# A change to a kernel

A Trainium2 kernel in Tile. Each change is traced through the code before it is run; then its result is given, and at the end why.

## The inputs

From the reference program:

~~~python
D_MODEL = 1024
BATCH = 1
SEQ = 128
DEPTH = 1
DEC_BATCH = 1
DEC_SEQ = 1024
PAST_LEN = 128
GRID_W = 64
POOL_GROUPS = 4
POOL_GROUP_WIDTH = 128
POOL_WIDTH = POOL_GROUPS * POOL_GROUP_WIDTH
POOL_WINDOWS = (2, 4, 8, 16)
LRU_WIDTH = D_MODEL
LRU_HEADS = 16
LRU_HEAD_DIM = LRU_WIDTH // LRU_HEADS
CONV_WIDTH = 4
CONV_LEFT = 2
LRU_C = 8.0
N_EXPERTS = 16
EXPERT_FF = 2048
CAPACITY_FACTOR = 2
N_MOD = 6
IN_WIDTH = POOL_WIDTH + LRU_WIDTH + 2 * D_MODEL
EPS = 1e-6
kernel_name = 'hybrid_pool_rglru_ecmoe_diffusion_step'
_drawn_inputs = setup_inputs
def setup_inputs(seed: int = 0) -> dict:
    key = jax.random.key(seed)
    ks = jax.random.split(key, 32)
    f32 = jnp.float32
    D, P, R, H, Dh, E, F = D_MODEL, POOL_WIDTH, LRU_WIDTH, LRU_HEADS, LRU_HEAD_DIM, N_EXPERTS, EXPERT_FF
    def nrm(k, shape, s):
        return jax.random.normal(k, shape, f32) * s
    a0 = jax.random.uniform(ks[19], (DEPTH, 2, R), f32, 0.9, 0.999)
    return {
        'x_prompt': nrm(ks[0], (BATCH, SEQ, D), 1.0),
        'x_sample': nrm(ks[1], (DEC_BATCH, DEC_SEQ, D), 1.0),
        'state_lru': nrm(ks[2], (DEC_BATCH, DEPTH, 2, R), 0.5),
        'c': nrm(ks[3], (DEC_BATCH, D), 1.0),
        'c_ctx': nrm(ks[4], (D,), 1.0),
        'norm1_g': 1.0 + nrm(ks[5], (DEPTH, D), 0.02),
        'norm2_g': 1.0 + nrm(ks[6], (DEPTH, D), 0.02),
        'final_g': 1.0 + nrm(ks[7], (D,), 0.02),
        'w_mod': nrm(ks[8], (DEPTH, D, N_MOD * D), 0.5 * D ** -0.5),
        'b_mod': nrm(ks[9], (DEPTH, N_MOD * D), 0.02),
        'w_in': nrm(ks[10], (DEPTH, D, IN_WIDTH), D ** -0.5),
        'pool_w': nrm(ks[11], (DEPTH, POOL_GROUPS, POOL_GROUP_WIDTH, POOL_GROUP_WIDTH), POOL_GROUP_WIDTH ** -0.5),
        'pool_scale': 1.0 + nrm(ks[12], (DEPTH, P), 0.02),
        'conv_w': nrm(ks[13], (DEPTH, CONV_WIDTH, R), CONV_WIDTH ** -0.5),
        'conv_b': nrm(ks[14], (DEPTH, R), 0.02),
        'lru_wr': nrm(ks[15], (DEPTH, 2, H, Dh, Dh), Dh ** -0.5),
        'lru_br': nrm(ks[16], (DEPTH, 2, R), 0.02),
        'lru_wi': nrm(ks[17], (DEPTH, 2, H, Dh, Dh), Dh ** -0.5),
        'lru_bi': nrm(ks[18], (DEPTH, 2, R), 0.02),
        'lru_lambda': jnp.log(a0) - jnp.log1p(-a0),
        'w_br_pool': nrm(ks[20], (DEPTH, P, D), P ** -0.5),
        'w_br_lru': nrm(ks[21], (DEPTH, R, D), R ** -0.5),
        'w_out': nrm(ks[22], (DEPTH, D, D), D ** -0.5),
        'router_w': nrm(ks[23], (DEPTH, D, E), D ** -0.5),
        'exp_w1': nrm(ks[24], (DEPTH, E, D, F), D ** -0.5),
        'exp_w3': nrm(ks[25], (DEPTH, E, D, F), D ** -0.5),
        'exp_w2': nrm(ks[26], (DEPTH, E, F, D), F ** -0.5),
    }
def setup_inputs(seed=0):
    import zlib
    import numpy as np
    out = dict(_drawn_inputs(seed))
    spreads = {}
    factors = {'state_lru': 6.698,
     'norm1_g': 3.91,
     'norm2_g': 8.0,
     'final_g': 7.812,
     'pool_scale': 8.0,
     'lru_br': 8.0,
     'lru_bi': 7.358,
     'conv_b': 3.486}
    for name, (base, spread) in spreads.items():
        noise = np.random.default_rng([zlib.crc32(name.encode()), seed]).standard_normal(out[name].shape)
        drawn = base * np.exp(spread * noise) if base else spread * noise
        out[name] = jnp.asarray(drawn.astype(out[name].dtype))
    for name, factor in factors.items():
        out[name] = (out[name] * factor).astype(out[name].dtype)
    return out
~~~

## The kernel

This version passes the check below. Parts that the changes do not touch are left out, as marked.

~~~python
from contextlib import ExitStack
import concourse.bass as bass
import concourse.tile as tile
from concourse import mybir
from concourse._compat import with_exitstack
from concourse.masks import make_identity
F32 = mybir.dt.float32
F32R = mybir.dt.float32r
BF16 = mybir.dt.bfloat16
I32 = mybir.dt.int32
U32 = mybir.dt.uint32
AF = mybir.ActivationFunctionType
OP = mybir.AluOpType
# ... lines 14 to 16 left out
P = 128
D = 1024
KD = D // P
SP = 128
SL = 1024
T = SP + SL
NT = T // P
CH = 384
NCH = T // CH
PW = 512
KP = PW // P
E = 16
# ... lines 29 to 32 left out
S = CAP + PCAP
EPS = 1e-6
LW = 1161
LT = 1158
# ... lines 37 to 40 left out
def hybrid_step_kernel(ctx: ExitStack, tc: tile.TileContext, x_prompt, x_sample, state_lru, c, c_ctx,
# ... lines 42 to 45 left out
    V, A, G, PE, SY = nc.vector, nc.scalar, nc.gpsimd, nc.tensor, nc.sync
    def x_rows(i):
        return x_prompt[0] if i == 0 else x_sample[0, (i - 1) * P:i * P, :]
    const = ctx.enter_context(tc.tile_pool(name="const", bufs=1))
    dram = ctx.enter_context(tc.tile_pool(name="dram", bufs=1, space=DRAM))
    tpp = ctx.enter_context(tc.tile_pool(name="tpp", bufs=2, space=PSUM))
    ctx.enter_context(tc.manual_schedule())
    def tp_tile():
        return tpp.tile([P, 512], F32, name="tp")
    yh_d = dram.tile([KD, P, T], F32R, name="yh_d")
    yl_d = dram.tile([KD, P, T], F32R, name="yl_d")
    m_d = dram.tile([KD, P, T], F32, name="m_d")
    g2_d = dram.tile([KD, P, T], F32, name="g2_d")
    rows_d = dram.tile([8, D], F32, name="rows_d")
    hn_d = dram.tile([T, D], F32, name="hn_d")
    x3_d = dram.tile([SL, D], F32, name="x3_d")
    wstk = ExitStack()
    wp = wstk.enter_context(tc.tile_pool(name="wp", bufs=4, side="right"))
    p1 = ExitStack()
# ... lines 65 to 70 stand in the diff
        return bass.AP(tensor=ap.tensor, offset=ap.offset, ap=[[P, n], [1, P]])
    IA, ofs = {}, 0
    for nm, ap, n in (("c", c, 8), ("ctx", c_ctx, 8), ("n1", norm1_g, 8), ("n2", norm2_g, 8),
# ... lines 74 to 90 stand in the diff
        return col_a[:, IA[nm] + j:IA[nm] + j + 1]
    def cb(nm, j):
        return col_b[:, IB[nm] + j:IB[nm] + j + 1]
    lamc = col_a[:, IA["lam"]:IA["lam"] + 16]
    nk = const.tile([P, 16], F32, name="nk")
    pk = const.tile([P, 16], F32, name="pk")
    l_a = ini.tile([P, 16], F32, name="l_a")
    l_e = ini.tile([P, 16], F32, name="l_e")
    l_z = ini.tile([P, 16], F32, name="l_z")
    l_q = ini.tile([P, 16], F32, name="l_q")
    def softplus():
        A.activation(l_a, lamc, AF.Abs)
        A.activation(l_e, l_a, AF.Exp, scale=-1.0)
        V.tensor_scalar(l_z, l_e, 2.0, None, op0=OP.add)
        V.reciprocal(l_z, l_z)
        V.tensor_tensor(l_z, l_e, l_z, op=OP.mult)
        V.tensor_tensor(l_q, l_z, l_z, op=OP.mult)
        V.tensor_scalar(l_a, l_q, 1.0 / 17.0, 1.0 / 15.0, op0=OP.mult, op1=OP.add)
        for n in (13, 11, 9, 7, 5, 3, 1):
            V.tensor_tensor(l_a, l_a, l_q, op=OP.mult)
            V.tensor_scalar(l_a, l_a, 1.0 / n, None, op0=OP.add)
        V.tensor_tensor(l_a, l_a, l_z, op=OP.mult)
        V.tensor_scalar(l_e, lamc, -1.0, 0.0, op0=OP.mult, op1=OP.max)
        V.scalar_tensor_tensor(l_a, l_a, 2.0, l_e, op0=OP.mult, op1=OP.add)
        V.tensor_scalar(pk, l_a, 8.0, None, op0=OP.mult)
        V.tensor_scalar(nk, l_a, -8.0, None, op0=OP.mult)
    def rms(ss, tag, n):
# ... lines 118 to 120 left out
        def go(s, which=(0, 1)):
# ... lines 122 to 127 left out
            V.tensor_tensor(q[:, s], q[:, s], v[:, s], op=OP.mult)
            V.tensor_tensor(q[:, s], q[:, s], r[:, s], op=OP.add)
            V.tensor_scalar(q[:, s], q[:, s], 0.5, None, op0=OP.mult)
            V.reciprocal(r[:, s], q[:, s])
        return r, go
    modc = const.tile([P, 3, 2, 16], F32, name="modc")
    s1 = const.tile([P, 2, KD], F32, name="s1")
    modcol = const.tile([P, 8, KD], F32, name="modcol")
    st_c = const.tile([P, 2, KD], F32, name="st_c")
    ss1 = const.tile([P, NT], F32, name="ss1")
    ss2 = const.tile([P, NT], F32, name="ss2")
    ss3 = const.tile([P, NT], F32, name="ss3")
    rs1, go1 = rms(ss1, "a", NT)
    rs2, go2 = rms(ss2, "b", NT)
    rs3, go3 = rms(ss3, "c", NT)
    pa = ExitStack()
# ... lines 144 to 161 stand in the diff
        PE.matmul(out, whi, xlo, start=False, stop=False)
        PE.matmul(out, wlo, xhi, start=False, stop=last)
    hn_hi = big.tile([P, KD, T], F32R, name="hn_hi", tag="H1")
    hn_lo = big.tile([P, KD, T], F32R, name="hn_lo", tag="H2")
    wm = w_mod[0]
    pmod = ExitStack()
    mrp = pmod.enter_context(tc.tile_pool(name="mrp", bufs=1, side="right"))
    def mod_cols(g, a0, na, mrow):
        t = tp_tile()
        for a in range(na):
            PE.transpose(t[:, 4 * a:4 * a + 4], mrow[:, a * P:(a + 1) * P], ident[:4, :4])
        tv = t[:, :4 * na].rearrange("p (a r) -> p a r", r=4)
        bm = col_b[:, IB["bm"] + g * 16 + a0:IB["bm"] + g * 16 + a0 + na]
        mtmp = mrp.tile([P, na, 2], F32, name="mtmp", bufs=2)
        V.tensor_tensor(mtmp, tv[:, :, 0:2], bm[:, :, None].to_broadcast([P, na, 2]), op=OP.add)
        V.tensor_tensor(modc[:, g, :, a0:a0 + na].rearrange("p z a -> p a z"), tv[:, :, 2:4], mtmp, op=OP.add)
# ... lines 178 to 198 stand in the diff
            need.append((i, w[:, c0:c0 + P], KP if kind == "bp" else KD, P))
    raws, spl = {}, {}
    issued = [0]
# ... lines 202 to 209 stand in the diff
    def do_split(n):
# ... lines 211 to 219 stand in the diff
        for k in range(kt):
            mm3(a3[:, ch, :CH], hi[:, k, :], lo[:, k, :], xh[:, k, cs], xl[:, k, cs], k == 0, k == kt - 1)
            if hook is not None:
                hook(k)
    def dense(w, kt, xh, xl):
        a3 = acc_tile()
        for ch in range(NCH):
            dense_chunk(a3, w, kt, xh, xl, ch)
# ... lines 228 to 246 stand in the diff
    tpb = tp_tile()
    PE.transpose(tpb[:, :n_b], par_b[:n_b], ident[:n_b, :n_b])
    V.tensor_copy(col_b[:, :n_b], tpb[:, :n_b])
# ... lines 250 to 346 stand in the diff
    sgp = psg.enter_context(tc.tile_pool(name="sgp", bufs=2))
    lw = ExitStack()
    lp = lw.enter_context(tc.tile_pool(name="lp", bufs=1))
    vpad = lp.tile([P, LW], F32, name="vpad")
    for a, b in ((0, 2), (LL, LL + 2), (1156, LW)):
        G.memset(vpad[:, a:b], 0.0)
    graw = lp.tile([P, 4, P], F32, name="graw")
    G.memset(graw, 0.0)
    LR = {}
    def load_gates(j):
        for m, w in enumerate((lru_wr, lru_wi)):
            for h in range(2):
                SY.dma_start(graw[h * 64:(h + 1) * 64, 2 * m:2 * m + 2, h * 64:(h + 1) * 64],
                             w[0, :, 2 * j + h].rearrange("z d e -> d z e"))
    def v_evac(a3):
        A.copy(vpad[:, 2:2 + SP], a3[:, 0, :SP])
        A.copy(vpad[:, 132:132 + 256], a3[:, 0, SP:CH])
        A.copy(vpad[:, 388:388 + 768].rearrange("p (a b) -> p a b", a=2), a3[:, 1:3, :CH])
    def conv(j):
        vc = lp.tile([P, LT], F32, name="vc", bufs=2)
        V.tensor_scalar(vc, vpad[:, 2:2 + LT], ca("cw", 16 + j), ca("cb", j), op0=OP.mult, op1=OP.add)
        for k, o in ((0, 0), (1, 1), (3, 3)):
            V.scalar_tensor_tensor(vc, vpad[:, o:o + LT], ca("cw", 8 * k + j), vc, op0=OP.mult, op1=OP.add)
        vhi = lp.tile([P, LT], F32R, name="vhi")
        vlo = lp.tile([P, LT], F32R, name="vlo")
        V.tensor_copy(vhi, vc)
        G.tensor_tensor(vlo, vc, vhi.bitcast(F32), op=OP.subtract)
        ghi = lp.tile([P, 4, P], F32R, name="ghi")
        glo = lp.tile([P, 4, P], F32R, name="glo")
        V.tensor_copy(ghi, graw)
        V.tensor_tensor(glo, graw, ghi.bitcast(F32), op=OP.subtract)
        if j + 1 < KD:
            load_gates(j + 1)
        LR[j] = (vc, vhi, vlo, ghi, glo)
    def gates(j):
        vc, vhi, vlo, ghi, glo = LR[j]
        gt = []
        for m in range(4):
            a3 = acc_tile()
            for ch in range(3):
                cs = slice(ch * 386, (ch + 1) * 386)
                mm3(a3[:, ch, :386], ghi[:, m, :], glo[:, m, :], vhi[:, cs], vlo[:, cs], True, True)
            r = lp.tile([P, LT], F32, name="gate", bufs=5)
# ... lines 390 to 395 stand in the diff
            A.activation(t, gt[z], AF.Tanh, scale=pk[:, 8 * z + j:8 * z + j + 1])
            tt.append(t)
        for z in range(2):
            A.activation(gt[z], gt[z], AF.Exp, scale=nk[:, 8 * z + j:8 * z + j + 1])
            q = lp.tile([P, LT], F32, name="lq", bufs=1)
            A.activation(q, gt[z], AF.Square)
            V.scalar_tensor_tensor(tt[z], q, 1.0, tt[z], op0=OP.add, op1=OP.mult)
        for z in range(2):
            G.tensor_tensor(gt[2 + z], gt[2 + z], vc, op=OP.mult)
        for z in range(2):
            A.activation(tt[z], tt[z], AF.Sqrt)
            V.tensor_tensor(gt[2 + z], gt[2 + z], tt[z], op=OP.mult)
        LR[j] = (gt, tt)
    def scans(j):
        gt, tt = LR.pop(j)
        for z in range(2):
            for n, (a, b) in enumerate(((0, SP), (LL, LL + SL))):
                init = 0.0 if n == 0 else cb("state", 8 * z + j)
                o, aa, uu = (t[:, a:b] for t in (tt[z], gt[z], gt[2 + z]))
                if z:
                    o, aa, uu = o[:, ::-1], aa[:, ::-1], uu[:, ::-1]
                V.tensor_tensor_scan(o, aa, uu, init, op0=OP.mult, op1=OP.add)
        V.tensor_copy(st_c[:, 0, j:j + 1], tt[0][:, SP - 1:SP])
        V.tensor_copy(st_c[:, 1, j:j + 1], tt[1][:, 0:1])
        yh = lp.tile([P, T], F32R, name="yh", tag="lq", bufs=1)
        yl = lp.tile([P, T], F32R, name="yl", tag="gate", bufs=5)
        for a, b, o in ((0, SP, 0), (LL, LL + SL, SP)):
            n = b - a
            V.tensor_tensor(tt[0][:, a:b], tt[0][:, a:b], tt[1][:, a:b], op=OP.add)
            V.tensor_copy(yh[:, o:o + n], tt[0][:, a:b])
            G.tensor_tensor(yl[:, o:o + n], tt[0][:, a:b], yh[:, o:o + n].bitcast(F32), op=OP.subtract)
        G.dma_start(yh_d[j], yh)
        G.dma_start(yl_d[j], yl)
# ... lines 429 to 432 left out
    PADT = PADL + 144
    pool_sb = {}
    def pool_setup():
        dp = pdp.enter_context(tc.tile_pool(name="dp", bufs=1, reuse_waits="tile"))
        pool_sb["dp"] = dp
        yp = dp.tile([P, 2, KP, T], F32R, name="yp", tag="D")
        pool_sb["yh"], pool_sb["yl"] = yp[:, 0], yp[:, 1]
        pp = pool_sb["pool"] = ppk.enter_context(tc.tile_pool(name="pp", bufs=1, reuse_waits="tile"))
        pool_sb["pad"] = ppad = pp.tile([P, PADT], F32, name="ppad")
# ... lines 442 to 447 stand in the diff
                for q in range(w // 2):
# ... lines 449 to 460 stand in the diff
        pro = ppad[:, PADL + 8:PADL + 8 + SP]
        A.copy(pro, a3[:, 0, :SP])
        A.copy(lat[:, 0:4], a3[:, 0, SP:CH].rearrange("p (r c) -> p r c", c=GW))
        for q in range(2):
            A.copy(lat[:, 4 + 6 * q:10 + 6 * q], a3[:, 1 + q, :CH].rearrange("p (r c) -> p r c", c=GW))
        cur, a, b = ppad, 0, PADT
        bufs = [pp.tile([P, PADT], F32, name=f"pw{i}") for i in range(2)]
        for n in range(g + 1):
            nx = bufs[n % 2]
            l, r = (1, 0) if n == 0 else (1 << (n - 1), 1 << (n - 1))
            V.tensor_tensor(nx[:, a + l:b - r], cur[:, a:b - r - l], cur[:, a + l + r:b], op=OP.add)
            cur, a, b = nx, a + l, b - r
        pl = bufs[(g + 1) % 2][:, :T]
        cl = cur[:, :PADL].rearrange("p (r c) -> p r c", c=80)[:, :, 8:8 + GW]
        cp = cur[:, PADL + 8:PADL + 8 + SP]
        pll = pl[:, SP:].rearrange("p (r c) -> p r c", c=GW)
        icb = pool_sb["icl"][:, g, None, :].to_broadcast([P, 16, GW])
        V.tensor_tensor(pll, cl, icb, op=OP.mult)
# ... lines 479 to 484 stand in the diff
        V.tensor_tensor(plo, pl, ph.bitcast(F32), op=OP.subtract)
        pool_sb[g] = (pl, ph, plo)
    def pool_mm(g):
        pl, ph, plo = pool_sb[g]
        a3 = acc_tile()
        for ch in range(NCH):
            cs = slice(ch * CH, (ch + 1) * CH)
            mm3(a3[:, ch, :CH], pool_sb["pwh"][:, g, :], pool_sb["pwl"][:, g, :], ph[:, cs], plo[:, cs], True, True)
        A.activation(pl.rearrange("p (a b) -> p a b", a=3), a3[:, :, :CH], AF.Copy, scale=cb("ps", g))
        V.tensor_copy(pool_sb["yh"][:, g, :], pl)
        G.tensor_tensor(pool_sb["yl"][:, g, :], pl, pool_sb["yh"][:, g, :].bitcast(F32), op=OP.subtract)
    mod_ps = {}
    def mod_block(q, h, w):
        t = mod_ps.setdefault(q, tp_tile() if h == 0 else None)
        hi, lo = w
        for k in range(4):
            kk = 4 * h + k
            PE.matmul(t[:, :256], cond[:, kk, :], hi[:, k, :], start=kk == 0, stop=False)
            PE.matmul(t[:, :256], cond[:, kk, :], lo[:, k, :], start=False, stop=kk == KD - 1)
        if h:
            mrow = mrp.tile([4, 256], F32, name="mrow", bufs=2)
            A.copy(mrow, t[:4, :256])
            later.append([5, lambda: mod_cols(1 + q // 8, 2 * (q % 8), 2, mrow)])
    def mod_rows():
        for z in range(2):
            V.tensor_copy(modcol[:, z, :], modc[:, 1, z, :8])
            V.scalar_tensor_tensor(modcol[:, 2 + z, :], modc[:, 2, z, :8], 1.0, col_a[:, IA["n2"]:IA["n2"] + KD],
# ... lines 512 to 522 stand in the diff
        return g
    g1s = {}
    late = []
# ... lines 526 to 542 stand in the diff
            d[0] -= 1
            if d[0] <= 0:
# ... lines 545 to 560 stand in the diff
            a3 = dense(w, KP, pool_sb["yh"], pool_sb["yl"])
        elif kind == "bl":
            a3 = acc_tile()
            hi, lo = w
            for ch in range(NCH):
                cs = slice(ch * CH, (ch + 1) * CH)
                for k in range(KD):
                    PE.matmul(a3[:, ch, :CH], hi[:, k, :], y_hi[:, k, cs], start=k == 0, stop=False)
                    PE.matmul(a3[:, ch, :CH], lo[:, k, :], y_hi[:, k, cs], start=False, stop=False)
            for ch in range(NCH):
                cs = slice(ch * CH, (ch + 1) * CH)
                for k in range(KD):
                    PE.matmul(a3[:, ch, :CH], hi[:, k, :], y_lo[:, k, cs], start=False, stop=k == KD - 1)
        else:
            a3 = dense(w, KD, hn_hi, hn_lo)
        for f in late:
            f()
# ... lines 578 to 603 stand in the diff
            G.dma_start(m_d[j], g1s.pop(j))
        else:
            g = sgp.tile([P, T], F32, name="sg")
            m = sgp.tile([P, T], F32, name="sg")
            G.dma_start(g, g2_d[j])
# ... lines 609 to 622 stand in the diff
    pw = ExitStack()
    acc2 = pw.enter_context(tc.tile_pool(name="acc2", bufs=6, space=PSUM))
# ... lines 625 to 642 stand in the diff
    x2p = route.tile([P, D], F32, name="x2p")
    lg = route.tile([P, NT, E], F32, name="lg")
    pgv = route.tile([P, 2], F32, name="pgv")
    pgf = route.tile([P, 2], F32, name="pgf")
    pgi = route.tile([P, 2], I32, name="pgi")
    lgv = route.tile([P, E], F32, name="lgv")
    lgi = route.tile([P, E], I32, name="lgi")
    lgn = route.tile([P, E], I32, name="lgn")
    mx = route.tile([P, NT], F32, name="mx")
# ... lines 652 to 654 left out
    G.iota(iof, pattern=[[1, P]], base=1, channel_multiplier=0, allow_small_or_imprecise_dtypes=True)
    sp = ctx.enter_context(tc.tile_pool(name="sp", bufs=1, side="right"))
# ... lines 657 to 661 left out
    gt = sp.tile([P, 8, E], BF16, name="gt")
    eq = sp.tile([P, 8, E], BF16, name="eq")
    sta = sp.tile([P, 8, E], F32, name="sta")
    stb = sp.tile([P, 8, E], F32, name="stb")
    for n in range(15):
        for j in range(4):
            G.memset(bits[:, n, j:j + 1], j << (28 - 2 * n))
    G.memset(th, 0.0)
    G.memset(met, 1.0)
    prk = ExitStack()
# ... lines 672 to 696 stand in the diff
        ps = acc2.tile([P, 512], F32, name="a2")
        ts = slice(i * P, (i + 1) * P)
        for k in range(KD):
            mm3_t(ps, mg_hi[:, k, ts], mg_lo[:, k, ts], wo_hi[:, k, hs], wo_lo[:, k, hs], k == 0, k == KD - 1)
            for f in mid if k == 3 else ():
                f()
        tmp = tk.tile([P, 512], F32, name="tmp", bufs=1)
        V.tensor_tensor(tmp, ps, g1r[z][:, hs], op=OP.mult)
        (G if z else V).tensor_tensor(x2s[i][:, hs], x2s[i][:, hs], tmp, op=OP.add)
    def mm3_t(out, xhi, xlo, whi, wlo, first, last):
        PE.matmul(out, xhi, whi, start=first, stop=False)
        PE.matmul(out, xlo, whi, start=False, stop=False)
        PE.matmul(out, xhi, wlo, start=False, stop=last)
# ... lines 710 to 716 left out
        A.activation(hns[i], x2s[i], AF.Square, accum_out=ss2[:, i:i + 1])
# ... lines 718 to 721 left out
        V.tensor_tensor(hn, hn, mrows[z][1], op=OP.add)
# ... lines 723 to 749 left out
        V.tensor_reduce(m, l, axis=AX.X, op=OP.max)
# ... lines 751 to 754 left out
        V.tensor_reduce(m, l, axis=AX.X, op=OP.add)
# ... lines 756 to 762 left out
    G.iota(iop, pattern=[[0, 1]], base=1, channel_multiplier=1, allow_small_or_imprecise_dtypes=True)
    V.tensor_scalar(tri, iof, iop, None, op0=OP.is_lt)
    upto = route.tile([P, P], BF16, name="upto")
    V.tensor_scalar(upto, iof, iop, None, op0=OP.is_ge)
# ... lines 767 to 778 left out
    def first_rank(i, a, b, c):
# ... lines 780 to 785 left out
        if a <= i < b:
            s = slice(i * P, (i + 1) * P)
            V.scalar_tensor_tensor(beat[:, s], arow[:, s], m, tri, op0=OP.is_equal, op1=OP.mult,
                                   accum_out=wins[:, i, 3:4])
# ... lines 790 to 836 left out
        for n, src in enumerate((pval, pixf)):
# ... lines 838 to 845 left out
        V.tensor_scalar(pgf, pgf, 1.0, None, op0=OP.add)
    later = []
# ... lines 848 to 907 left out
    raw, hl = {}, {}
    def load_chunk(n):
        if n < NC:
            r = ew.tile([P, 8, 256], F32, name="raw", bufs=RB)
# ... lines 912 to 915 left out
            hl[n] = (ew.tile([P, 8, 256], F32R, name="hi", bufs=HB), ew.tile([P, 8, 256], BF16, name="lo", bufs=HB))
            A.copy(hl[n][0], raw[n])
    def split_lo(n, m=6):
        if 0 <= n < NC:
            hi, lo = hl[n]
# ... lines 921 to 935 left out
    def x_fetch(src, idx, tag="xg"):
        xg = ew.tile([P, D], F32, name="xg", tag=tag, bufs=2 if tag == "rows" else 1)
        G.indirect_dma_start(out=xg, out_offset=None, in_=src,
                             in_offset=bass.IndirectOffsetOnAxis(ap=idx, axis=0))
# ... lines 940 to 958 left out
    V.tensor_reduce(rank, wins, axis=AX.X, op=OP.add)
    V.tensor_scalar(rank, rank, 1.0, None, op0=OP.add)
# ... lines 961 to 970 left out
    ep = pe.enter_context(tc.tile_pool(name="ep", bufs=1, reuse_waits="tile"))
# ... lines 972 to 990 left out
        V.tensor_tensor(gt, l8, tb, op=OP.is_gt)
        V.tensor_tensor(eq, l8, tb, op=OP.is_equal)
# ... lines 993 to 1004 left out
        V.scalar_tensor_tensor(stb, stb, float(CAP), stb, op0=OP.is_le, op1=OP.mult)
        V.tensor_tensor(slo, sta, stb, op=OP.add)
# ... lines 1007 to 1025 left out
    def x_parts(xf, eng=G):
# ... lines 1027 to 1033 left out
    def products(ws, x2, xb, first, last, step=None):
        for a, w, k0 in ws:
            for r in range(2):
                for k in range(8):
                    kk = k0 + k
# ... lines 1039 to 1042 left out
        for a, w, k0 in ws:
            for r in range(2):
                for k in range(8):
                    kk = k0 + k
# ... lines 1047 to 1061 left out
        G.indirect_dma_start(out=x3_d[:, :], out_offset=bass.IndirectOffsetOnAxis(ap=lgi[:, e:e + 1], axis=0),
                             in_=rows, in_offset=None, compute_op=OP.add)
    def finish_prompt(g):
# ... lines 1065 to 1070 left out
        for h in range(2):
            hs = slice(h * 512, (h + 1) * 512)
# ... lines 1073 to 1077 left out
        for h in range(2):
            hs = slice(h * 512, (h + 1) * 512)
# ... lines 1080 to 1090 left out
    for e in range(E):
# ... lines 1092 to 1095 left out
        for fb in range(4):
            hs = []
# ... lines 1098 to 1127 left out
            hf = ep.tile([P, 4, 2 * S], F32R, name=f"hh{fb}")
# ... lines 1129 to 1172 left out
    A.dma_start(fg, bass.AP(tensor=final_g.tensor, offset=final_g.offset, ap=[[0, P], [1, D]]))
# ... lines 1174 to 1178 left out
            x3s[i] = ew.tile([P, 8, 256], F32, name="raw", bufs=RB).rearrange("p a b -> p (a b)")[:, :D]
# ... lines 1180 to 1182 left out
            os[i] = ew.tile([P, 8, 256], F32R, name="hi", bufs=HB).rearrange("p a b -> p (a b)")[:, :D].bitcast(F32)
# ... lines 1184 to 1199 left out
def kernel(**inputs):
# ... lines 1201 to 1207 left out
    for name in _INS:
        a = _np.ascontiguousarray(inputs[name])
        arrays[f"in_{name}_dram"] = a
        args.append(nc.dram_tensor(f"in_{name}_dram", a.shape, _mybir.dt.from_np(a.dtype), kind="ExternalInput").ap())
    for i, (shape, dtype) in enumerate(_OUTS):
        dt = _mybir.dt.from_np(_np.dtype(dtype))
        args.append(nc.dram_tensor(f"out_{i}_dram", shape, dt, kind="ExternalOutput").ap())
# ... lines 1215 to 1218 left out
~~~

## The check

Each version is built for the chip and then run in the instruction-level simulator with its race detector on. The run must end, and the outputs must be finite and agree with the reference within bounds. A version can fail by a data race, a semaphore race, a deadlock, NaN or inf, wrong values, a read of memory that it has not written, or a refusal by the build. The simulator fills memory that was never written with NaN and refuses most reads of bytes that still belong to an earlier tile. Tile gives a tile its slot at its first write; tiles of one tag take their slots in the order in which the code first writes them, while other ready work may be reordered; a deadlock over slots is found when the kernel is built.

## Change 1, to the kernel above

~~~diff
--- before.py
+++ after.py
@@ -65,6 +65,8 @@
     big = p1.enter_context(tc.tile_pool(name="big", bufs=1))
     pst = ExitStack()
     ini = pst.enter_context(tc.tile_pool(name="ini", bufs=1))
+    ident = const.tile([P, P], F32, name="ident")
+    make_identity(nc, ident)
     par_a = ini.tile([P, P], F32, name="par_a")
     par_b = ini.tile([P, P], F32, name="par_b")
     def flat(ap, n):
@@ -74,17 +76,15 @@
                                      ("cw", conv_w, 32), ("cb", conv_b, 8), ("br", lru_br, 16),
                                      ("bi", lru_bi, 16), ("lam", lru_lambda, 16)):
         IA[nm] = ofs
-        A.dma_start(par_a[ofs:ofs + n], flat(ap, n))
+        (A if nm in ("c", "ctx", "n1", "n2") else G).dma_start(par_a[ofs:ofs + n], flat(ap, n))
         ofs += n
     n_a = ofs
     IB, ofs = {}, 0
     for nm, ap, n in (("state", state_lru, 16), ("bm", b_mod, 48), ("ps", pool_scale, 4)):
         IB[nm] = ofs
-        A.dma_start(par_b[ofs:ofs + n], flat(ap, n))
+        G.dma_start(par_b[ofs:ofs + n], flat(ap, n))
         ofs += n
     n_b = ofs
-    ident = const.tile([P, P], F32, name="ident")
-    make_identity(nc, ident)
     col_a = const.tile([P, P], F32, name="col_a")
     col_b = const.tile([P, P], F32, name="col_b")
     def ca(nm, j):
@@ -144,18 +144,19 @@
     acc = pa.enter_context(tc.tile_pool(name="acc", bufs=2, space=PSUM))
     def acc_tile():
         return acc.tile([P, 3, 512], F32, name="a3")
-    def split(raw):
-        hi = wp.tile([P, 1024], F32R, name="hi")
-        lo = wp.tile([P, 1024], F32R, name="lo")
+    def split(raw, to=None, eng=V):
+        hi, lo = to if to else [wp.tile([P, 1024], F32R, name=n) for n in ("hi", "lo")]
         sh = list(raw.shape[1:])
         h, l = hi, lo
         if len(sh) == 2:
             h = hi[:, :sh[0] * sh[1]].rearrange("p (a b) -> p a b", a=sh[0])
             l = lo[:, :sh[0] * sh[1]].rearrange("p (a b) -> p a b", a=sh[0])
         A.copy(h, raw)
-        V.tensor_tensor(l, raw, h.bitcast(F32), op=OP.subtract)
+        eng.tensor_tensor(l, raw, h.bitcast(F32), op=OP.subtract)
         return h, l
-    def raw_tile():
+    def raw_tile(i=None):
+        if i is not None and i < HEAD and i % 6 < 3:
+            return xsp.tile([P, 1024], F32, name="araw", bufs=3)
         return wp.tile([P, 1024], F32, name="raw", bufs=3)
     def mm3(out, whi, wlo, xhi, xlo, first, last):
         PE.matmul(out, whi, xhi, start=first, stop=False)
@@ -178,21 +179,29 @@
     seq = []
     for j in range(8):
         seq += [("v", j), ("g2", j)]
-    seq += [("g1", 0), ("p", 0), ("p", 1), ("p", 2), ("p", 3), ("g1", 1), ("bp", 0), ("bp", 1)]
-    for j in range(2, 8):
+    seq.insert(-1, ("g1", 0))
+    seq += [("p", 0), ("p", 1), ("p", 2), ("p", 3), ("g1", 1), ("bp", 0), ("bp", 1)]
+    for j in range(2, 6):
         seq += [("g1", j), ("bp", j)]
+    seq += [("g1", 6), ("g1", 7), ("bp", 6), ("bp", 7)]
     full = [("v", 0), ("v", 1), ("g2", 0), ("g2", 1)]
     for n, jb in enumerate(seq[4:]):
         full.append(jb)
         if n < 32:
             full.append(("m", n))
-    seq = full + [("bl", j) for j in range(8)]
+    head = [("a", n) for n in range(8)] + [("v", 0), ("v", 1)] + [("a", n) for n in range(8, 16)]
+    seq = head + full[2:] + [("bl", j) for j in range(8)]
+    HEAD, AR = len(head), 6
     first = {"v": 512, "p": 0, "g1": 1536, "g2": 2560, "bp": 0, "bl": 0}
     need = []
     for i, (kind, j) in enumerate(seq):
         if kind == "m":
             q, h = divmod(j, 2)
             need.append((i, wm[h * 512:(h + 1) * 512, 2048 + q * 256:2048 + (q + 1) * 256], 4, 256))
+        elif kind == "a":
+            g, k = divmod(j, 8)
+            need.append((i, wm[k * P:(k + 1) * P, :2 * D].rearrange("p (z f) -> p z f", z=2)
+                         [:, :, g * 512:(g + 1) * 512], 2, 512))
         else:
             w = w_br_pool[0] if kind == "bp" else w_br_lru[0] if kind == "bl" else w_in[0]
             c0 = first[kind] + j * P
@@ -202,8 +211,8 @@
     def issue(n):
         while issued[0] < min(n, len(need)):
             i, w, kt, nc_ = need[issued[0]]
-            v = raw_tile()[:, :kt * nc_].rearrange("p (k f) -> p k f", k=kt)
-            SY.dma_start(v, w.rearrange("(k p) f -> p k f", p=P))
+            v = raw_tile(i)[:, :kt * nc_].rearrange("p (k f) -> p k f", k=kt)
+            SY.dma_start(v, w if seq[i][0] == "a" else w.rearrange("(k p) f -> p k f", p=P))
             raws[i] = v
             issued[0] += 1
     done_split = [0]
@@ -211,9 +220,13 @@
         while done_split[0] < min(n, len(seq)):
             i = done_split[0]
             issue(i + 1)
-            spl[seq[i]] = split(raws.pop(i))
+            if i < 8 and i % 2:
+                spl[seq[i]] = raws.pop(i)
+            else:
+                spl[seq[i]] = split(raws.pop(i), vsp[seq[i][1]] if seq[i] in head[8:10] else None,
+                                    G if seq[i][0] == "a" and i % 2 else V)
             done_split[0] += 1
-            issue(i + 3)
+            issue(i + (AR if i + AR < HEAD else 3))
     def dense_chunk(a3, w, kt, xh, xl, ch, hook=None):
         hi, lo = w
         cs = slice(ch * CH, (ch + 1) * CH)
@@ -228,19 +241,28 @@
         return a3
     p0 = ExitStack()
     xsp = p0.enter_context(tc.tile_pool(name="xsp", bufs=1))
-    xs = xsp.tile([P, NT, D], F32, name="xs")
+    xs = xsp.tile([P, NT + 3, D], F32, name="xs")
     junk = xsp.tile([P, D], F32, name="junk")
-    wraw = []
-    def load_wm(q):
-        r = xsp.tile([P, 1024], F32, name="wraw", bufs=7)
-        SY.dma_start(r, wm[(q // 2) * P:(q // 2 + 1) * P, (q % 2) * 1024:(q % 2 + 1) * 1024])
-        wraw.append(r)
-    def load_x(i):
-        SY.dma_start(xs[:, i, :], x_rows(i))
-    for q in range(7):
-        load_wm(q)
-    mp = [acc_tile(), acc_tile()]
-    wsp = [split(wraw[q]) for q in range(2)]
+    vsp = [[xsp.tile([P, 1024], F32R, name=f"v{n}{j}") for n in ("h", "l")] for j in range(2)]
+    for i in range(NT):
+        SY.dma_start(xs[:, i + 3, :], x_rows(i))
+    issue(AR)
+    def sq1(g):
+        for i in range(3 * g, 3 * g + 3):
+            A.activation(junk, xs[:, i + 3, :], AF.Square, accum_out=ss1[:, i:i + 1])
+    def norm1(g):
+        for i in range(3 * g, 3 * g + 3):
+            V.tensor_scalar(xs[:, i + 3, :], xs[:, i + 3, :], rs1[:, i:i + 1], None, op0=OP.mult)
+    zer = ini.tile([P, P], F32, name="zer")
+    G.memset(zer, 0.0)
+    cond = mrp.tile([P, KD, P], F32R, name="cond")
+    for k in range(KD):
+        V.tensor_copy(cond[:, k, :], zer)
+    sq1(0)
+    sq1(1)
+    go1(slice(0, 6))
+    norm1(0)
+    norm1(1)
     tpa = tp_tile()
     PE.transpose(tpa[:, :n_a], par_a[:n_a], ident[:n_a, :n_a])
     A.copy(col_a[:, :n_a], tpa[:, :n_a])
@@ -250,97 +272,114 @@
     sil = mrp.tile([P, 2, KD], F32, name="sil")
     A.activation(sil[:, 0, :], col_a[:, IA["ctx"]:IA["ctx"] + KD], AF.Silu)
     A.activation(sil[:, 1, :], col_a[:, IA["c"]:IA["c"] + KD], AF.Silu)
-    zer = ini.tile([P, P], F32, name="zer")
-    G.memset(zer, 0.0)
-    cond = mrp.tile([P, KD, P], F32R, name="cond")
-    for k in range(KD):
-        V.tensor_copy(cond[:, k, :], zer)
+    sil4 = mrp.tile([P, KD, 4], F32, name="sil4")
+    G.memset(sil4, 0.0)
     for z in range(2):
         V.tensor_copy(cond[:, :, z], sil[:, z, :])
+        V.tensor_copy(sil4[:, :, z], sil[:, z, :])
     for z in range(2):
         V.tensor_tensor(cond[:, :, 2 + z], sil[:, z, :], cond[:, :, z].bitcast(F32), op=OP.subtract)
-    def sq1(g):
-        for i in range(3 * g, 3 * g + 3):
-            A.activation(junk, xs[:, i, :], AF.Square, accum_out=ss1[:, i:i + 1])
-    def norm1(g):
-        go1(slice(3 * g, 3 * g + 3))
-        for i in range(3 * g, 3 * g + 3):
-            V.tensor_scalar(xs[:, i, :], xs[:, i, :], rs1[:, i:i + 1], None, op0=OP.mult)
-    for q in range(2 * KD):
-        k, h = divmod(q, 2)
-        hi, lo = wsp[q] if q < 2 else split(wraw[q])
-        if q + 7 < 2 * KD:
-            load_wm(q + 7)
-        if q == 1:
-            for i in range(3):
-                load_x(i)
-        if q == 10:
-            sq1(0)
-        if q == 13:
-            norm1(0)
-        for n in range(2):
-            ch = 2 * h + n
-            o = mp[ch // 3][:, ch % 3, :]
-            PE.matmul(o, cond[:, k, :], hi[:, n * 512:(n + 1) * 512], start=k == 0, stop=False)
-            PE.matmul(o, cond[:, k, :], lo[:, n * 512:(n + 1) * 512], start=False, stop=k == KD - 1)
-        if q == 9:
-            issue(2)
-            for i in range(3, NT):
-                load_x(i)
-    def hn_cols(ch, k):
-        cs = slice(ch * CH, (ch + 1) * CH)
+    xv = xs[:, :NT].rearrange("p i d -> p (i d)").rearrange("p (g k t) -> p k g t", g=3, k=KD)
+    def x_cols1(g, h):
+        t = acc_tile()
+        for i in range(3):
+            for k in range(4):
+                kk = 4 * h + k
+                PE.transpose(t[:, i, k * P:(k + 1) * P], xs[:, 3 * g + 3 + i, kk * P:(kk + 1) * P], ident)
+        o = xv[:, 4 * h:4 * h + 4, g].rearrange("p k (i t) -> p i k t", i=3)
+        v = t.rearrange("p i (k t) -> p i k t", k=4)
+        if h:
+            A.copy(o, v)
+        else:
+            V.tensor_copy(o, v)
+    def hn_cols(k):
+        for x, z in ((xv[:, k, 0, :SP], 0), (xv[:, k, 0, SP:], 1), (xv[:, k, 1:], 1)):
+            V.tensor_scalar(x, x, s1[:, z, k:k + 1], modc[:, 0, z, k:k + 1], op0=OP.mult, op1=OP.add)
+        A.copy(hn_hi[:, k, :].rearrange("p (g t) -> p g t", g=3), xv[:, k])
+    def hn_low(k):
+        (G if k % 4 == 3 else V).tensor_tensor(
+            hn_lo[:, k, :].rearrange("p (g t) -> p g t", g=3), xv[:, k],
+            hn_hi[:, k, :].bitcast(F32).rearrange("p (g t) -> p g t", g=3), op=OP.subtract)
+    mps = {}
+    def mod_first(g, k):
+        if k == 0:
+            mps[g] = [tp_tile(), tp_tile()]
+        w = spl.pop(("a", 8 * g + k))
+        if g == 0 and k % 2:
+            for z in range(2):
+                PE.matmul(mps[g][z][:4], sil4[:, k, :], w[:, z, :], start=False, stop=k == KD - 1)
+            return
+        hi, lo = w
+        for w in (hi, lo):
+            for z in range(2):
+                PE.matmul(mps[g][z][:4], cond[:, k, :4], w[:, z, :], start=w is hi and k == 0, stop=w is lo and k == KD - 1)
+    def mod_second(g):
+        mrow = xsp.tile([P, D], F32, name="mrow1", tag="junk")[:4].rearrange("p (z f) -> p z f", z=2)
+        A.copy(mrow[:, 0, :], mps[g][0][:4])
+        V.tensor_copy(mrow[:, 1, :], mps[g][1][:4])
         t = tp_tile()
-        for q in range(3):
-            PE.transpose(t[:, q * P:(q + 1) * P], xs[:, 3 * ch + q, k * P:(k + 1) * P], ident)
-        f = xsp.tile([P, CH], F32, name="hf", bufs=2)
-        for a, b, z in ([(0, SP, 0), (SP, CH, 1)] if ch == 0 else [(0, CH, 1)]):
-            sc, bi = s1[:, z, k:k + 1], modc[:, 0, z, k:k + 1]
-            if k % 3:
-                A.activation(f[:, a:b], t[:, a:b], AF.Identity, bias=bi, scale=sc)
-            else:
-                V.tensor_scalar(f[:, a:b], t[:, a:b], sc, bi, op0=OP.mult, op1=OP.add)
-        if k % 3:
-            V.tensor_copy(hn_hi[:, k, cs], f)
-        else:
-            A.copy(hn_hi[:, k, cs], f)
-        (G if k % 3 == 2 else V).tensor_tensor(hn_lo[:, k, cs], f, hn_hi[:, k, cs].bitcast(F32), op=OP.subtract)
-    mrow = xsp.tile([4, 2048], F32, name="mrow")
-    for n in range(4):
-        src = mp[n // 3][:4, n % 3, :]
-        if n % 2:
-            V.tensor_copy(mrow[:, n * 512:(n + 1) * 512], src)
-        else:
-            A.copy(mrow[:, n * 512:(n + 1) * 512], src)
-    mod_cols(0, 0, 16, mrow)
-    for z in range(2):
-        V.scalar_tensor_tensor(s1[:, z, :], modc[:, 0, z, 8:], 1.0, col_a[:, IA["n1"]:IA["n1"] + KD],
-                               op0=OP.add, op1=OP.mult)
+        for a in range(8):
+            PE.transpose(t[:, 4 * a:4 * a + 4], mrow[:, a // 4, (a % 4) * P:(a % 4 + 1) * P], ident[:4, :4])
+        tv = t[:, :32].rearrange("p (b a r) -> p b a r", b=2, r=4)
+        for b in range(2):
+            bm = col_b[:, IB["bm"] + 8 * b + 4 * g:IB["bm"] + 8 * b + 4 * g + 4]
+            mtmp = mrp.tile([P, 4, 2], F32, name="mtmp1", bufs=2)
+            V.tensor_tensor(mtmp, tv[:, b, :, 0:2], bm[:, :, None].to_broadcast([P, 4, 2]), op=OP.add)
+            V.tensor_tensor(modc[:, 0, :, 8 * b + 4 * g:8 * b + 4 * g + 4].rearrange("p z a -> p a z"),
+                            tv[:, b, :, 2:4], mtmp, op=OP.add)
+        for z in range(2):
+            V.scalar_tensor_tensor(s1[:, z, 4 * g:4 * g + 4], modc[:, 0, z, 8 + 4 * g:12 + 4 * g], 1.0,
+                                   col_a[:, IA["n1"] + 4 * g:IA["n1"] + 4 * g + 4], op0=OP.add, op1=OP.mult)
+    def dense_v(j, k):
+        hi, lo = spl["v", j]
+        for ch in range(NCH):
+            cs = slice(ch * CH, (ch + 1) * CH)
+            mm3(va[j][:, ch, :CH], hi[:, k, :], lo[:, k, :], hn_hi[:, k, cs], hn_lo[:, k, cs], k == 0, k == KD - 1)
+    sq1(2)
+    go1(slice(6, 9))
+    x_cols1(0, 0)
+    x_cols1(0, 1)
     do_split(2)
+    norm1(2)
+    x_cols1(1, 0)
+    x_cols1(1, 1)
+    do_split(4)
+    mod_first(0, 0)
+    mod_first(0, 1)
+    x_cols1(2, 0)
+    x_cols1(2, 1)
+    for k in range(2, KD):
+        do_split(min(2 * k + 1, 9))
+        mod_first(0, k)
+    mod_second(0)
+    va = [acc_tile(), acc_tile()]
+    hn_cols(0)
+    hn_cols(1)
+    hn_low(0)
+    do_split(10)
+    done = 0
     for k in range(KD):
-        hn_cols(0, k)
-        if k == 2:
-            sq1(1)
+        if k == 3:
+            mod_second(1)
+            hn_cols(4)
+        elif k != 2 and k + 2 < KD:
+            hn_cols(k + 2)
+        if k == 3:
+            hn_cols(5)
+        if k + 1 < KD:
+            hn_low(k + 1)
+        m = (2, 5, 8)[min(k, 2)]
+        do_split(10 + m)
+        for j in range(2):
+            dense_v(j, k)
+        while done < m:
+            mod_first(1, done)
+            done += 1
         if k == 5:
-            norm1(1)
-    va = [acc_tile(), acc_tile()]
-    def dense_v(j, ch, hook=None):
-        dense_chunk(va[j], spl["v", j], KD, hn_hi, hn_lo, ch, hook)
-    def hook1(k):
-        hn_cols(1, k)
-        if k == 2:
-            sq1(2)
-        if k == 5:
-            norm1(2)
-    dense_v(0, 0, hook1)
-    dense_v(1, 0)
-    dense_v(0, 1, lambda k: hn_cols(2, k))
-    do_split(4)
-    dense_v(1, 1)
-    dense_v(0, 2)
-    dense_v(1, 2)
+            softplus()
+    do_split(HEAD + 2)
     spl.pop(("v", 0))
     spl.pop(("v", 1))
-    softplus()
     p0.close()
     pst.close()
     psg = ExitStack()
@@ -390,6 +429,9 @@
             A.activation(r.rearrange("p (a b) -> p a b", a=3), a3[:, :, :386], AF.Sigmoid,
                          bias=ca("br" if m < 2 else "bi", 8 * (m % 2) + j))
             gt.append(r)
+        LR[j] = (vc, gt)
+    def gates_rest(j):
+        vc, gt = LR[j]
         tt = []
         for z in range(2):
             t = lp.tile([P, LT], F32, name="lt", bufs=2)
@@ -442,6 +484,8 @@
         G.memset(ppad, 0.0)
         pool_sb["icl"] = icl = pp.tile([P, 4, GW], F32, name="icl")
         pool_sb["icp"] = icp = pp.tile([P, 4, P], F32, name="icp")
+        pwr = pp.tile([P, 4, P], F32, name="pwr", tag="ph")
+        SY.dma_start(pwr, pool_w[0].rearrange("g c d -> c g d"))
         for g, w in enumerate(WINDOWS):
             for t, n in ((icl, GW), (icp, P)):
                 G.memset(t[:, g, :], 1.0 / w)
@@ -449,12 +493,9 @@
                     G.memset(t[:, g, q:q + 1], 1.0 / (q + w // 2))
                 for q in range(n - w // 2 + 1, n):
                     G.memset(t[:, g, q:q + 1], 1.0 / (n - q + w // 2))
-        pwr = pp.tile([P, 4, P], F32, name="pwr", tag="ph")
-        G.dma_start(pwr, pool_w[0].rearrange("g c d -> c g d"))
-        pool_sb["pwh"] = pwh = pp.tile([P, 4, P], F32R, name="pwh")
-        pool_sb["pwl"] = pwl = pp.tile([P, 4, P], F32R, name="pwl")
-        V.tensor_copy(pwh, pwr)
-        V.tensor_tensor(pwl, pwr, pwh.bitcast(F32), op=OP.subtract)
+        pool_sb["pwr"] = pwr
+        pool_sb["pwh"] = pp.tile([P, 4, P], F32R, name="pwh")
+        pool_sb["pwl"] = pp.tile([P, 4, P], F32R, name="pwl")
     def pool_evac(g, a3):
         pp, ppad = pool_sb["pool"], pool_sb["pad"]
         lat = ppad[:, :PADL].rearrange("p (r c) -> p r c", c=80)[:, :, 8:8 + GW]
@@ -479,6 +520,10 @@
         V.tensor_tensor(pll, pll, lat, op=OP.subtract)
         V.tensor_tensor(pl[:, :SP], cp, pool_sb["icp"][:, g, :], op=OP.mult)
         V.tensor_tensor(pl[:, :SP], pl[:, :SP], pro, op=OP.subtract)
+        if g == 0:
+            pwr, pwh, pwl = (pool_sb[n] for n in ("pwr", "pwh", "pwl"))
+            V.tensor_copy(pwh, pwr)
+            V.tensor_tensor(pwl, pwr, pwh.bitcast(F32), op=OP.subtract)
         ph = pp.tile([P, T], F32R, name="ph", tag="ph")
         plo = pp.tile([P, T], F32R, name="plo")
         V.tensor_copy(ph, pl)
@@ -512,11 +557,19 @@
                                    op0=OP.add, op1=OP.mult)
             V.tensor_copy(modcol[:, 4 + z, :], modc[:, 1, z, 8:])
             V.tensor_copy(modcol[:, 6 + z, :], modc[:, 2, z, 8:])
+        later.append([2, mod_rows_out])
+    def mod_rows_out():
         t = tp_tile()
         PE.transpose(t[:64, :P], modcol.rearrange("p a b -> p (a b)"), ident)
         mr = mrp.tile([64, P], F32, name="mr", bufs=1)
         A.copy(mr, t[:64, :P])
         SY.dma_start(rows_d.rearrange("r (j q) -> (r j) q", q=P), mr)
+    def states():
+        t = tp_tile()
+        PE.transpose(t[:16, :P], st_c.rearrange("p a b -> p (a b)"), ident)
+        sto = mrp.tile([64, P], F32, name="mr", bufs=1)[:16]
+        A.copy(sto, t[:16, :P])
+        SY.dma_start(new_state.rearrange("a b z (j q) -> (a b z j) q", q=P), sto)
     def gate_evac(a3):
         g = sgp.tile([P, T], F32, name="sg")
         A.activation(g.rearrange("p (a b) -> p a b", a=3), a3[:, :, :CH], AF.Sigmoid)
@@ -526,17 +579,21 @@
     later = []
     load_gates(0)
     v_evac(va[0])
+    conv(0)
     for j in range(2):
-        do_split(5 + j)
-        conv(j)
-        if j:
-            scans(0)
+        do_split(HEAD + 1 + j)
         a3 = dense(spl.pop(("g2", j)), KD, hn_hi, hn_lo)
+        if j == 0:
+            v_evac(va[1])
         A.dma_start(g2_d[j], gate_evac(a3))
         if j == 0:
-            v_evac(va[1])
-        gates(j)
-    for i in range(4, len(seq)):
+            gates(0)
+            conv(1)
+            do_split(HEAD + 4)
+            gates_rest(0)
+        else:
+            scans(0)
+    for i in range(HEAD + 2, len(seq)):
         kind, j = seq[i]
         do_split(i + 4)
         for d in list(later):
@@ -545,16 +602,13 @@
                 d[1]()
                 later.remove(d)
         if kind == "bl" and j == 0:
-            y_lo = big.tile([P, KD, T], F32R, name="y_lo", tag="H1")
-            for ch in range(NCH):
-                cs = slice(ch * CH, (ch + 1) * CH)
-                G.dma_start(y_lo[:, :, cs], yl_d[:, :, cs].rearrange("k p t -> p k t"))
             mg_hi = pool_sb["dp"].tile([P, KD, T], F32R, name="mg_hi", tag="D")
             mg_lo = big.tile([P, KD, T], F32R, name="mg_lo", tag="H2")
         if kind == "m":
             mod_block(j // 2, j % 2, spl.pop((kind, j)))
             if j == 31:
-                later.append([6, mod_rows])
+                later.append([5, mod_rows])
+                later.append([1, states])
             continue
         w = spl.pop((kind, j))
         if kind == "bp":
@@ -578,26 +632,39 @@
         late = []
         if kind == "v":
             v_evac(a3)
+            gates(j - 1)
             conv(j)
-            scans(j - 1)
+            do_split(i + 5)
+            gates_rest(j - 1)
         elif kind == "p":
             pool_evac(j, a3)
             late.append(lambda j=j: pool_mm(j))
         elif kind == "g1":
             g1s[j] = gate_evac(a3)
             if j == 0:
-                scans(KD - 1)
-                lw.close()
-                pool_setup()
+                scans(KD - 2)
+                gates(KD - 1)
+                do_split(i + 5)
+                gates_rest(KD - 1)
             if j == 3:
                 ppk.close()
                 yhp = pyh.enter_context(tc.tile_pool(name="yhp", bufs=1, reuse_waits="tile"))
                 y_hi = yhp.tile([P, KD, T], F32R, name="y_hi")
                 for k in range(KD):
                     G.dma_start(y_hi[:, k, :], yh_d[k])
+            if j == KD - 1:
+                y_lo = big.tile([P, KD, T], F32R, name="y_lo", tag="H1")
+                for ch in range(NCH):
+                    cs = slice(ch * CH, (ch + 1) * CH)
+                    G.dma_start(y_lo[:, :, cs], yl_d[:, :, cs].rearrange("k p t -> p k t"))
         elif kind == "g2":
             A.dma_start(g2_d[j], gate_evac(a3))
-            gates(j)
+            if j < KD - 1:
+                scans(j - 1)
+            else:
+                scans(j)
+                lw.close()
+                pool_setup()
         elif kind == "bp":
             gv = g1s[j].rearrange("p (a b) -> p a b", a=3)
             V.tensor_tensor(gv, gv, a3[:, :, :CH], op=OP.mult)
@@ -609,14 +676,17 @@
             G.dma_start(m, m_d[j])
             gv = g.rearrange("p (a b) -> p a b", a=3)
             V.tensor_tensor(gv, gv, a3[:, :, :CH], op=OP.mult)
-            V.tensor_tensor(g, g, m, op=OP.add)
-            A.copy(mg_hi[:, j, :], g)
-            V.tensor_tensor(mg_lo[:, j, :], g, mg_hi[:, j, :].bitcast(F32), op=OP.subtract)
-    t = tp_tile()
-    PE.transpose(t[:16, :P], st_c.rearrange("p a b -> p (a b)"), ident)
-    sto = sgp.tile([P, T], F32, name="sg")[:16, :P]
-    A.copy(sto, t[:16, :P])
-    SY.dma_start(new_state.rearrange("a b z (j q) -> (a b z j) q", q=P), sto)
+            def merged(n, g=g, m=m, j=j):
+                if n == 0:
+                    V.tensor_tensor(g, g, m, op=OP.add)
+                    A.copy(mg_hi[:, j, :], g)
+                else:
+                    V.tensor_tensor(mg_lo[:, j, :], g, mg_hi[:, j, :].bitcast(F32), op=OP.subtract)
+            if j < KD - 1:
+                merged(0)
+                merged(1)
+    def row(r):
+        return bass.AP(tensor=rows_d.tensor, offset=rows_d.offset + r * D, ap=[[0, P], [1, D]])
     pyh.close()
     pa.close()
     wop = pyh.enter_context(tc.tile_pool(name="wop", bufs=1, reuse_waits="tile"))
@@ -625,18 +695,30 @@
     wo_hi = wop.tile([P, KD, D], F32R, name="wo_hi")
     wo_lo = big.tile([P, KD, D], F32R, name="wo_lo", tag="H1")
     wos = []
-    for k in range(4):
-        wos.append(raw_tile())
-        SY.dma_start(wos[k], w_out[0, k * P:(k + 1) * P, :])
-    for k in range(KD):
-        for h in range(2):
-            hs = slice(h * 512, (h + 1) * 512)
-            A.copy(wo_hi[:, k, hs], wos[k][:, hs])
-            (G if k % 4 == 3 else V).tensor_tensor(wo_lo[:, k, hs], wos[k][:, hs], wo_hi[:, k, hs].bitcast(F32),
-                                                   op=OP.subtract)
-        if k + 4 < KD:
-            wos.append(raw_tile())
-            SY.dma_start(wos[k + 4], w_out[0, (k + 4) * P:(k + 5) * P, :])
+    def load_wo(n):
+        h, q = divmod(n, 4)
+        wos.append(raw_tile().rearrange("p (k f) -> p k f", k=2))
+        SY.dma_start(wos[n], w_out[0, 2 * q * P:2 * (q + 1) * P, h * 512:(h + 1) * 512]
+                     .rearrange("(k p) f -> p k f", p=P))
+    for n in range(3):
+        load_wo(n)
+    g1r, mrows = {1: wop.tile([P, D], F32, name="g1r1")}, {}
+    G.dma_start(g1r[1], row(1))
+    x2s = {}
+    for i in (1, 2):
+        x2s[i] = sgp.tile([P, T], F32, name="sg")[:, :D]
+        G.dma_start(x2s[i], x_rows(i))
+    for n in range(8):
+        if n in (1, 2):
+            merged(n - 1)
+        h, q = divmod(n, 4)
+        for k in range(2):
+            hi = wo_hi[:, 2 * q + k, h * 512:(h + 1) * 512]
+            A.copy(hi, wos[n][:, k])
+            (G if (n, k) in ((1, 1), (3, 1), (5, 1), (7, 1)) else V).tensor_tensor(
+                wo_lo[:, 2 * q + k, h * 512:(h + 1) * 512], wos[n][:, k], hi.bitcast(F32), op=OP.subtract)
+        if n + 3 < 8:
+            load_wo(n + 3)
     pmod.close()
     wstk.close()
     route = ctx.enter_context(tc.tile_pool(name="route", bufs=1, side="right"))
@@ -672,25 +754,20 @@
     rk = prk.enter_context(tc.tile_pool(name="rk", bufs=1, side="right", reuse_waits="tile"))
     ptk = ExitStack()
     tk = ptk.enter_context(tc.tile_pool(name="tk", bufs=2, side="right", reuse_waits="tile"))
-    def row(r):
-        return bass.AP(tensor=rows_d.tensor, offset=rows_d.offset + r * D, ap=[[0, P], [1, D]])
     rw = tk.tile([P, KD, E], F32, name="rw", bufs=1)
     SY.dma_start(rw, router_w[0].rearrange("(k p) e -> p k e", p=P))
-    g1r, mrows = {}, {}
     def load_mrows(z):
         mrows[z] = [tk.tile([P, D], F32, name=n, bufs=1) for n in ("s2r", "t2r")]
         for n in range(2):
             SY.dma_start(mrows[z][n], row(2 + 2 * n + z))
-    for z in (1, 0):
-        g1r[z] = tk.tile([P, D], F32, name=f"g1r{z}", bufs=1)
-        SY.dma_start(g1r[z], row(z))
     load_mrows(1)
-    x2s = {}
+    g1r[0] = tk.tile([P, D], F32, name="g1r0", bufs=1)
+    SY.dma_start(g1r[0], row(0))
     SY.dma_start(x2p, x_rows(0))
     def project(i, h, mid=()):
         z = 1 if i else 0
         hs = slice(h * 512, (h + 1) * 512)
-        if h == 0:
+        if h == 0 and i not in x2s:
             x2s[i] = x2p if i == 0 else sgp.tile([P, T], F32, name="sg")[:, :D]
             if i:
                 SY.dma_start(x2s[i], x_rows(i))
~~~

### Trace

1. Hunks in order.
   - `ident` moves ahead of the parameter loads. Most parameter loads go from the A queue to the G queue.
   - `split` gains `to` and `eng`. `raw_tile(i)` gains tag `araw`, 3 slots in `xsp`.
   - `seq` gets a head of 18 jobs (a0-a7, v0, v1, a8-a15), `g1 0` before `g2 7`, and `g1 6, g1 7, bp 6, bp 7`.
   - `issue` and `do_split` run 6 raws ahead. Odd a1..a7 stay unsplit.
   - The norm phase uses `xs` of 12 rows with transposes written back into it, `sil4`, `mod_first`, `mod_second` and `vsp`.
   - `gates` is cut into `gates` and `gates_rest`; scans move. `pwr` loads on SY and is split in `pool_evac(0)`.
   - `mod_rows_out` and `states` are deferred. `y_lo` loads at `g1 7`. The last merge, the `w_out` load, `g1r1` and `x2s[1], x2s[2]` are rearranged.

2. Raw slots. `araw` takes n=0,1,2,6,7,8,12,13,14; `raw` takes 3,4,5,9,10,11,15,16,17, then 18 on. `issue(AR)` loads 0..5. Job 0 splits. After job 1, `issue(7)` loads 6 into the slot read by split 0. Job 2 issues 7; job 3 issues 8.
   Could load 8 wait for ever on tile 1, still to be read by `mod_first(0, 1)`? That matmul needs raw 1, `sil4` and `mps`, none behind load 8 on SY, so PE reaches it and SY goes on. Load 10 may wait for `mod_first(0, 3)` and load 11 for `mod_first(0, 5)`, while splits 6 and 8 need only loads 6 and 8. Split 9 follows `mod_second(0)`. No cycle forms.
   At the tail, job 11 issues up to 16, job 15 issues 17, and job 16 issues 18 into `wp`. The last `araw` is 14, split before `p0.close()`.

3. `hi`/`lo`, 4 slots each: a0, a2, a4, a6, then a8 on; v0 and v1 go to `vsp`. `m = 2, 5, 8` puts at most three unread splits ahead. In the main loop `do_split(i + 5)` follows the dense of job i, leaving i+1..i+4, exactly four.

4. Modulation sums. `start=w is hi and k == 0` opens each of two banks. Odd k of group 0 runs F32 `sil4[:, k, :]` against F32 raw with `start=False`. `sil4` columns 2 and 3 are zero, so rows 0 and 1 get the whole product and rows 2 and 3 get nothing; `tv[..., 2:4]` plus `tv[..., 0:2]` still sums correctly. The PSUM page of the Trainium skill says `first_mm` clears the bank on the quadrants written, here quadrant 0, and all later writes stay on rows 0-3. k=7 carries `stop`.
   Weight slice: `z` is shift or scale, `g` a half of 512. `mod_second` writes `8 * b + 4 * g`, which covers 0..15 over both groups. `mrow1` reuses `junk`, last touched by `sq1(2)`, emitted earlier.

5. Does the in-place transpose destroy input? Group g reads rows 3g+3..3g+5 and writes elements g*3072..g*3072+3071, rows 3g..3g+2. Group 0 writes the spare rows. Group 1 writes rows 3-5 after both halves of group 0 were transposed; group 2 writes rows 6-8 after group 1. All are accesses to one tile, which Tile orders. `norm1(2)` precedes `x_cols1(2, 0)`. The view size is 3*8*384 = 9216 = 9*1024.

6. Order of `hn_cols`: 0 and 1 before the loop; 2 at k=0; 3 at k=1; 4 and 5 at k=3 after `mod_second(1)`; 6 at k=4; 7 at k=5. `hn_low(k + 1)` always precedes the dense that reads it. Columns 0-3 use group 0 of `s1`, 4-7 use group 1. All eight `mod_first(1, ·)` are emitted by the end of k=2.

7. PSUM: `tpp` has two banks, `acc` six. `mps` holds both `tp` slots until its copies, and only then does `mod_second` request a third tile. `va` follows the last `x_cols1` copy. `dense` of `g2 0` can take the slot of `va[0]`, already evacuated.

8. LRU chain: conv(0), gates(0), conv(1), rest(0), scans(0); v2: gates(1), conv(2), rest(1); g2 2: scans(1); v7: gates(6), conv(7), rest(6); g1 0: scans(6), gates(7), rest(7); g2 7: scans(7), `lw.close()`, `pool_setup()`. Each index runs once. `vhi` and `ghi` are rewritten only after `gates` reads; `vc` has two slots. `gate` needs 4 + 1 of 5.

9. `sg` has two slots. With `g1 0` held, `g2 7` uses the other slot and frees it after its DMA; `g1 1` takes that one. A fixed rotation would demand `g1 0`'s slot, but Tile allocates from a free pool. Later `g1 6` and `g1 7` hold two, then both `bp` free them.
   At the end `g, m` of bl 7 fill both slots while G is given `x2s[1]` and `x2s[2]` DMAs. Does G block `merged`? `merged(0)` and `merged(1)` run on V and A. Before n=2 the only later G work is the (1,1) subtract, which holds raw 1; wos[2] is in its own slot, so V reaches `merged(1)`, G proceeds, then load 4.

10. `y_lo` takes H1 after `g1 7`, the last dense reading `hn_hi`; all `yl_d` writes are earlier. `pwr` is split before `ph` reuses its slot. `mod_rows` fires at bl 4, appends `[2, mod_rows_out]`, which fires at bl 6, ahead of `row(1)`; `rows_d` was already read through `row` behind a tracked DMA write. `states` fires at bl 0 and shares `mr`.

11. Space, early phase, bytes. `wp` 45056; `big` 73728; `xsp` 49152 + 4096 + 16384 + 12288 = 81920 (80896 before). Sum 200704; about 212,800 leaves about 12,100. `ini` 512*3 + 256 = 1792. `mrp` 4096 + 64 + 128 + 2048 + 64 + 64 + 512 = 6976. Printed `const`: ident and columns 1536, nk/pk 128, modc 384, s1 64, modcol 256, st_c 64, ss 192 = 2624. Total 11392, leaving about 740 for the tiles of `rms`, whose lines are left out (columns of 36 bytes each). Nothing printed exceeds the limit, though the margin is thin. `wop` is 32768 + 4096 = 36864, equal to `yhp`.

12. Weighing: no fault was followed to a failure. The riskiest new access is the transpose written back over `xs`, closed by `xs[:, 3 * g + 3 + i, ...]` lying one group beyond the written rows. Remaining risks are the tight early space and the `sg` order around `g1 0`. The version is expected to pass.

Verdict before the run: it passes the check (chance of passing: 77 in 100).

### Result

The version passed the check.

## Why change 1 passed

A near version read memory that it had not written, or went out of bounds:

~~~text
RuntimeError: Attempt to read data for sbuf tensor s1_109 (id: 18) accessed memory that's uninitialized
~~~

From that version to this one:

~~~diff
--- before.py
+++ after.py
@@ -363,5 +363,5 @@
             mod_second(1)
             hn_cols(4)
-        elif k + 2 < KD:
+        elif k != 2 and k + 2 < KD:
             hn_cols(k + 2)
         if k == 3:
@@ -608,6 +608,6 @@
             mod_block(j // 2, j % 2, spl.pop((kind, j)))
             if j == 31:
-                later.append([4, mod_rows])
-                later.append([5, states])
+                later.append([5, mod_rows])
+                later.append([1, states])
             continue
         w = spl.pop((kind, j))
~~~

The hazard is the read order over `s1` and `modc`. `hn_cols(k)` reads `s1[:, z, k:k + 1]`; columns 4 to 7 are first written by `mod_second(1)`, which runs at k=3. In the near version `elif k + 2 < KD:` also ran at k=2 and called `hn_cols(4)` one trip early, on columns without data. The message names that tile: `s1_109`, uninitialized. Now `elif k != 2 and k + 2 < KD:` skips that trip, and k=3 calls `mod_second(1)` before `hn_cols(4)` and `hn_cols(5)`.

In the second differing pair, the `mod_rows` line guards the same kind of read. Job `("m", 31)` appends `[5, lambda: mod_cols(...)]` for block 15, which writes `modc[:, 2, :, 14:16]`. With `[4, mod_rows]` the copy of `modc[:, 2, z, 8:]` would have been emitted at `bl` 3, before that write at `bl` 4 (not run: the message stops at `s1`). With `[5, mod_rows]` both fire at `bl` 4, and `mod_cols`, appended earlier, goes first.

The rule, first write before read in code order, comes from the check and the message.

On a chip. No chip run of this version is shown, and a pass in the simulator leaves that open.

The trace in hindsight. Step 6 decided it: `hn_cols` 4 and 5 "at k=3 after `mod_second(1)`", with all eight `mod_first(1, ·)` emitted by k=2, is the order that the near version broke, by an extra call of `hn_cols(4)` at k=2; the `mod_first` emission is the same in both. Step 10 counts the firing points correctly (`mod_rows` at `bl` 4, `mod_rows_out` at `bl` 6) but does not test `mod_rows` against the last `mod_cols`, due at the same `bl` 4; append order closes that. The final step named the in-place transpose as riskiest, where the near run failed on `s1`. Step 11 rested on the left-out tiles of `rms`, and step 9 on slots coming from a free pool; the pass settles that the build found space and no slot deadlock.

To carry over. When a computation is cut into halves or delayed by countdown entries, list for each column its first write and first read in emission order, including the trip just before the second half's write and entries that fall due in the same trip.
